# A change to a kernel

A Trainium2 kernel in Tile for eight cores. Each change is traced through the code before it is run; then its result is given, and at the end why.

## The inputs

From the reference program:

~~~python
D_MODEL = 1024
BATCH = 1
SEQ = 1024
DEPTH = 2
N_A_LAYERS = DEPTH // 2
N_B_LAYERS = DEPTH - N_A_LAYERS
A_HEADS = 16
A_HEAD_DIM = D_MODEL // A_HEADS
A_QKV_WIDTH = 3 * A_HEADS * A_HEAD_DIM
Q_BLOCK = 128
B_GROUPS = ((128, 1), (512, 4), (2048, 16))
B_N_GROUPS = len(B_GROUPS)
B_HEADS_PER_GROUP = 8
B_HEAD_DIM = 64
B_WINDOW_STEPS = 128
B_Q_WIDTH = B_N_GROUPS * B_HEADS_PER_GROUP * B_HEAD_DIM
B_OUT_WIDTH = B_HEADS_PER_GROUP * B_HEAD_DIM
B_KV_WIDTH = 2 * B_Q_WIDTH
ALIBI_TOTAL_HEADS = B_N_GROUPS * B_HEADS_PER_GROUP
D_FF = 2816
CONV_WIDTH = 3
RMS_EPS = 1e-6
kernel_name = "yoco_fox_dilated_convffn_hybrid"
_drawn_inputs = setup_float32
def setup_float32(seed: int = 0) -> dict:
    key = jax.random.key(0)
    ks = jax.random.split(key, 16)
    f32 = jnp.float32
    def nrm(k, shape, fan_in):
        return jax.random.normal(k, shape, f32) * (fan_in ** -0.5)
    def gain(k, shape):
        return 1.0 + 0.05 * jax.random.normal(k, shape, f32)
    return {
        "x": jax.random.normal(ks[0], (BATCH, SEQ, D_MODEL), f32),
        "a_w_in": nrm(ks[1], (N_A_LAYERS, D_MODEL, A_QKV_WIDTH + A_HEADS), D_MODEL),
        "a_b_f": 2.0 + 0.1 * jax.random.normal(ks[2], (N_A_LAYERS, A_HEADS), f32),
        "a_w_out": nrm(ks[3], (N_A_LAYERS, A_HEADS * A_HEAD_DIM, D_MODEL), A_HEADS * A_HEAD_DIM),
        "b_w_q": nrm(ks[4], (N_B_LAYERS, D_MODEL, B_Q_WIDTH), D_MODEL),
        "b_w_out": nrm(ks[5], (N_B_LAYERS, B_OUT_WIDTH, D_MODEL), B_OUT_WIDTH),
        "kv_norm_g": gain(ks[6], (D_MODEL,)),
        "w_kv": nrm(ks[7], (D_MODEL, B_KV_WIDTH), D_MODEL),
        "mix_norm_g": gain(ks[8], (DEPTH, D_MODEL)),
        "ffn_norm_g": gain(ks[9], (DEPTH, D_MODEL)),
        "ffn_w_up": nrm(ks[10], (DEPTH, D_MODEL, 2 * D_FF), D_MODEL),
        "ffn_conv_w": nrm(ks[11], (DEPTH, CONV_WIDTH, 2 * D_FF), CONV_WIDTH),
        "ffn_conv_b": 0.02 * jax.random.normal(ks[12], (DEPTH, 2 * D_FF), f32),
        "ffn_w_down": nrm(ks[13], (DEPTH, D_FF, D_MODEL), D_FF),
        "final_norm_g": gain(ks[14], (D_MODEL,)),
    }
def setup_float32(seed=0):
    import zlib
    import numpy as np
    out = dict(_drawn_inputs(seed))
    spreads = {}
    factors = {'kv_norm_g': 3.212, 'ffn_conv_b': 2.865}
    for name, (base, spread) in spreads.items():
        noise = np.random.default_rng([zlib.crc32(name.encode()), seed]).standard_normal(out[name].shape)
        drawn = base * np.exp(spread * noise) if base else spread * noise
        out[name] = __import__('jax').numpy.asarray(drawn.astype(out[name].dtype))
    for name, factor in factors.items():
        out[name] = (out[name] * factor).astype(out[name].dtype)
    return out
def setup_inputs():
    return {k: jnp.asarray(v).astype(jnp.bfloat16) for k, v in setup_float32(0).items()}
~~~

## The kernel

This version passes the check below. Parts that the changes do not touch are left out, as marked.

~~~python
import numpy as np
import ml_dtypes
import concourse.bass as bass
import concourse.tile as tile
from concourse import mybir
RG = [list(range(8))]
BF = mybir.dt.bfloat16
F32 = mybir.dt.float32
ACT = mybir.ActivationFunctionType
ALU = mybir.AluOpType
AX = mybir.AxisListType
NEG = -1e30
# ... lines 13 to 38 left out
def _mask_table():
# ... lines 40 to 50 left out
    for r in range(4):
        halo = j >= 4 * i + r
        cols += [halo, own1, prev1, own2, prev2]
    ok = np.concatenate(cols, axis=1)
    return np.where(ok, 0.0, NEG).astype(ml_dtypes.bfloat16)
def kernel(tc, ins, outs):
    nc = tc.nc
    out = outs[0]
    mm = nc.tensor.matmul
    V, S, G = nc.vector, nc.scalar, nc.gpsimd
    ident_d = nc.inline_tensor(np.eye(128, dtype=np.float32).astype(ml_dtypes.bfloat16), name="ident_c")
# ... lines 62 to 69 stand in the diff
    alibi_d = nc.inline_tensor(_alibi_table(), name="alibi_c")
    mask_d = nc.inline_tensor(_mask_table(), name="mask_c")
    pid = nc.partition_id(engines=[mybir.EngineType.SP, mybir.EngineType.Activation])
    from contextlib import ExitStack
    with ExitStack() as es:
        es.enter_context(tc.manual_schedule(engines={mybir.EngineType.SP, mybir.EngineType.PE, mybir.EngineType.Activation, mybir.EngineType.DVE}))
        cp = es.enter_context(tc.sbuf_pool(name="consts", bufs=1))
        wp = es.enter_context(tc.sbuf_pool(name="wts", bufs=1))
        ap_ = es.enter_context(tc.sbuf_pool(name="acts", bufs=1))
        sp = es.enter_context(tc.sbuf_pool(name="small", bufs=4))
# ... lines 80 to 90 stand in the diff
        nc.scalar.dma_start(out=gains[:, 0, :], in_=ins["mix_norm_g"][0].rearrange("(k p) -> p k", p=128))
        for t in range(1, 4):
            load_x(t)
        nc.sync.dma_start(out=w_in[:, :, 256:384], in_=wi[:, :, bass.ds(pid * 128 + 2048, 128)])
        nc.sync.dma_start(out=w_in[:, :, 384:386], in_=wi[:, :, bass.ds(pid * 2 + 3072, 2)])
        for j in range(2):
            nc.sync.dma_start(out=w_in[:, :, 128 * j:128 * j + 128], in_=wi[:, :, bass.ds(pid * 128 + 1024 * j, 128)])
        bft = cp.tile([128, 2], BF, name="bft")
# ... lines 99 to 116 stand in the diff
            cws = ins["ffn_conv_w"][l].rearrange("t (w c) -> c w t", w=2)
            cbs = ins["ffn_conv_b"][l].rearrange("(w c) -> c w", w=2)
            for ct in range(3):
                n = 128 if ct < 2 else 96
                off = pid * 352 + 128 * ct
                for w in range(2):
                    nc.sync.dma_start(out=cwb[0:n, ct, w, 0:3], in_=cws[bass.ds(off, n), w, :])
                nc.sync.dma_start(out=cwb[0:n, ct, :, 3], in_=cbs[bass.ds(off, n), :])
            wu = wp.tile([128, 8, 704], BF, name=f"w_up{l}", tag="w_up", bufs=1)
            src = ins["ffn_w_up"][l].rearrange("(k p) n -> p k n", p=128)
            for w in range(2):
# ... lines 128 to 146 stand in the diff
        lf = cp.tile([128, 8, 2], F32, name="lf")
        halo = cp.tile([128, 6, 2], BF, name="halo")
        dbl = [pp.tile([128, 1024], F32, name=f"dbl{j}") for j in range(2)]
        sgl = [pp.tile([128, 512], F32, name=f"sgl{j}") for j in range(4)]
        def pair(hd):
            return dbl[hd[1]]
        def bank(hd):
            return (dbl if hd[0] == "d" else sgl)[hd[1]][:, 0:512]
# ... lines 155 to 157 left out
        ev = {}
# ... lines 159 to 162 left out
        def add(prio, gen, at=0.0):
            g = [prio, gen, at, None, None, 0.0]
            gens.append(g)
            advance(g, None)
# ... lines 167 to 201 left out
        def run():
            while gens:
# ... lines 204 to 223 left out
                if LOG is not None:
                    LOG.append((start, c, e, g[0], g[1].__name__))
                g[2] = start + c + HOP
                g[4], g[5] = e, g[2]
                advance(g, e)
        def exch(h, dst, src, **pat):
            with tc.collective(replica_groups=RG, shared_outs=[dst], sems=1, stream=h) as cc:
# ... lines 231 to 237 stand in the diff
        for i in range(2):
            V.memset(Qa[i][64:67, :], 1.0)
# ... lines 240 to 248 stand in the diff
            yield ("pool", 0.55)
            G.tensor_tensor(rstd[:], ss[:], mhalf[:, 0:1], ALU.pow)
# ... lines 251 to 258 stand in the diff
            for k in range(8):
                nc.tensor.transpose(pt[:, 128 * k:128 * k + 128], xn[:, 128 * k:128 * k + 128], ident[:])
# ... lines 261 to 267 stand in the diff
        def g_fold(a, b, name):
            yield ("dve", 0.6)
            V.tensor_mul(w_in[:, :, a:b], w_in[:, :, a:b], gains[:, 0, :].unsqueeze(2).to_broadcast([128, 8, b - a]))
            yield ("sig", name)
        def g_vg(h):
            hs = slice(512 * h, 512 * h + 512)
            yield ("ev", "foldv")
            bk = yield ("get", "d")
            vz = pair(bk)
            for t in range(4):
                yield ("ev", ("hT0", 4 * h + t))
# ... lines 279 to 285 stand in the diff
            V.tensor_add(z[:].rearrange("p (a t) e -> p a t e", a=2), vv[:, :, :, 128:130], bft[:].unsqueeze(1).unsqueeze(1).to_broadcast([128, 2, 2, 2]))
            na = sp.tile([128, 4, 2], F32, name="na", tag=f"na{h}", bufs=1)
            V.scalar_tensor_tensor(na[:], z[:], -1.0, z[:], ALU.mult, ALU.min)
            yield ("act", 0.45)
            e = sp.tile([128, 4, 2], F32, name="e", tag=f"e{h}", bufs=1)
            S.activation(e[:], na[:], ACT.Exp)
            l1 = sp.tile([128, 4, 2], F32, name="l1", tag=f"l1{h}", bufs=1)
# ... lines 293 to 322 left out
        def g_qk(h, j):
            hs = slice(512 * h, 512 * h + 512)
            dst, sc = ((Qa, 0.125), (Ka, 1.0))[j]
            yield ("ev", f"fold{j}")
            for t in range(4):
                yield ("ev", ("hT0", 4 * h + t))
            bk = yield ("get", "any")
            p = bank(bk)
# ... lines 331 to 344 stand in the diff
            while unitsA:
                h, q, i = unitsA.pop(0)
                nk = 128 * (q + 1)
                for e in (("c", h), ("qk", h, 0), ("qk", h, 1)):
                    yield ("ev", e)
                if h == 0:
                    bk = yield ("get", "any")
# ... lines 352 to 388 left out
                for b in range(q + 1):
                    mm(o, PT[:, 128 * b:128 * b + 128], VA[:, b, 64 * i:64 * i + 64], start=(b == 0), stop=(b == q))
                yield ("put", ph)
                yield ("act", 0.2)
                osb = ap_.tile([128, 64], BF, name="osb", tag=f"osb{n}", bufs=1)
                S.activation(osb[:], o, ACT.Copy, scale=rl[:])
                yield ("pe", 0.07)
# ... lines 396 to 481 stand in the diff
            if h == 1:
                yield ("ev", ("z", l, 0, idx))
            ub = yield ("get", "ub")
            bk = yield ("get", "b")
            pw = bank(bk)[0:n, :]
# ... lines 487 to 510 stand in the diff
            yield ("dve", 0.27)
            A0 = ap_.tile([128, 512], BF, name="A0", tag=f"A0{iu}", bufs=1)
            V.tensor_scalar_mul(A0[0:n, :], u[0:n, 0:512], cw[0:n, ct, w, 0:1])
# ... lines 514 to 516 left out
            z = ap_.tile([128, 512], BF, name="zz", tag=f"z{idx}", bufs=1)
            V.tensor_add(z[0:n, :], A2[0:n, :], A1[0:n, :])
            yield ("put", uh)
            if w == 1:
# ... lines 521 to 525 left out
                th = ap_.tile([128, 512], BF, name="th", tag=f"th{it}", bufs=1)
# ... lines 527 to 532 left out
                yield ("put", ub)
                yield ("dve", 0.35)
                V.tensor_mul(th[0:n, :], th[0:n, :], z[0:n, :])
                W["th", l, h, ct] = (th, tk)
                yield ("sig", ("z", l, h, idx))
                yield ("sig", ("th", l, h, ct))
            else:
# ... lines 540 to 618 stand in the diff
            bk = yield ("get", "any")
            p = bank(bk)
# ... lines 621 to 657 stand in the diff
                h, r = unitsB.pop(0)
                for m in range(3):
                    yield ("ev", ("pB", h, m))
                QB, KB, VB, KH, masks = W["QB"], W["KB"], W["VB"], W["KH"], W["masks"]
# ... lines 662 to 738 left out
                for b, (vt, g) in enumerate(blocks):
                    mm(o, PT[:, 128 * b:128 * b + 128], VB[:, vt, 64 * g:64 * g + 64], start=(b == 0), stop=(b == nb - 1))
                yield ("put", tk)
                yield ("act", 0.2)
                osb = ap_.tile([128, 64], BF, name="osb", tag=f"osb{n}", bufs=1)
                S.activation(osb[:], o, ACT.Copy, scale=rl[:])
                yield ("pe", 0.07)
# ... lines 746 to 771 stand in the diff
            for h in range(2):
# ... lines 773 to 779 stand in the diff
            for g in range(3):
                off = pid * 64 + 512 * g
                load(wB[:, :, 64 * g:64 * g + 64], ins["b_w_q"][0].rearrange("(k p) n -> p k n", p=128)[:, :, bass.ds(off, 64)], 4)
                for e in range(2):
                    c0 = 192 + 192 * e + 64 * g
                    load(wB[:, :, c0:c0 + 64], ins["w_kv"].rearrange("(k p) n -> p k n", p=128)[:, :, bass.ds(off + 1536 * e, 64)], 4)
            yield ("sig", "wBl")
            yield ("sp", 3.0)
# ... lines 788 to 798 stand in the diff
            for g in range(3):
                nc.sync.dma_start(out=W["KB"][g][64:70, :], in_=alibi_d[bass.ds(pid, 1), g, 0:6, :].rearrange("o r n -> (o r) n"))
                nc.sync.dma_start(out=W["QB"][g][64:70, :], in_=alibi_d[bass.ds(pid, 1), g, 6:12, :].rearrange("o r n -> (o r) n"))
# ... lines 802 to 828 stand in the diff
            yield ("sig", "wB")
        W["woA"] = w_outA
        def g_cw(l, wu, cwb):
            yield ("lat", 15.0 if l == 1 else 35.0)
            yield ("dve", 0.15)
            cw = sp.tile([128, 3, 2, 4], F32, name="cw", tag="cw", bufs=2)
            V.tensor_copy(cw[:], cwb[:])
# ... lines 836 to 840 left out
        add(30, g_cw(0, *load_ffn(0)))
        def g_g32():
            yield ("dve", 0.1)
            V.tensor_copy(g32[:, 1:5, :], gains[:, 1:5, :])
        for t in range(8):
            add(2, g_norm(t), at=(2.8 + 0.8 * t if t < 4 else 7.5 + 0.8 * t))
        add(3, g_fold(256, 386, "foldv"), at=7.5)
# ... lines 848 to 853 stand in the diff
                add(5 + 10 * h, g_qk(h, j))
        for n in range(6):
            add(10, g_laneA(n))
# ... lines 857 to 863 stand in the diff
                add(24 + h + 10 * l, g_down(l, h))
            for m in (0, 2, 1):
                add(26 + h, g_projB(h, m))
            for r in range(5 if h == 0 else 4):
                add(26.5 + h, g_projV(h, r))
        add(50, g_load())
# ... lines 870 to 872 left out
~~~

## The check

Each version is built for the chip and then run in the instruction-level simulator with its race detector on. The run must end, and the outputs must be finite and agree with the reference within bounds. A version can fail by a data race, a semaphore race, a deadlock, NaN or inf, wrong values, a read of memory that it has not written, or a refusal by the build. The simulator fills memory that was never written with NaN and refuses most reads of bytes that still belong to an earlier tile. Tile gives a tile its slot at its first write; tiles of one tag take their slots in the order in which the code first writes them, while other ready work may be reordered; a deadlock over slots is found when the kernel is built. The race detector takes semaphore waits and drains, with what follows from them, as order. Queue order serves between TensorE's matmuls and transposes, except in the row-tile case below; on another engine it does not order a compute instruction's write after an earlier compute instruction's read, whatever the distance. It also counts as data races, when nothing orders them, two engines on one PSUM bank and 32-partition quadrant, reads included; two matmuls from different row tiles of one tiling mode into one bank and quadrant; and two Pool instructions in which different Q7 cores both read or both write the same 16 partitions, the cores being counted from each operand's start partition. A wait on an engine's compute instruction covers its earlier compute instructions. Most reads of SBUF or PSUM bytes last written under another tensor's name are refused, padding included.

## Change 1, to the kernel above

~~~diff
--- before.py
+++ after.py
@@ -62,8 +62,7 @@
     tri = np.tril(np.ones((128, 128), np.float32)).T
     f32c = np.concatenate(
         [-tri, -np.ones((128, 128), np.float32),
-         (np.arange(128)[:, None] % 64 == np.arange(128)[None, :] % 64).astype(np.float32) / 1024.0,
-         (np.arange(128)[:, None] % 64 == np.arange(64)[None, :]).astype(np.float32) / -1024.0], axis=1)
+         -np.eye(128, dtype=np.float32)], axis=1)
     f32c_d = nc.inline_tensor(np.ascontiguousarray(f32c), name="f32_c")
     cm_d = nc.inline_tensor(
         np.where(np.tril(np.ones((128, 128))) > 0, 0.0, NEG).astype(ml_dtypes.bfloat16), name="cmask_c")
@@ -80,11 +79,12 @@
         pp = es.enter_context(tc.psum_pool(name="psum", bufs=1))
         S.preload_act_table_set("natural_log_exp_and_others")
         ident = cp.tile([128, 128], BF, name="ident")
-        x_sb = [wp.tile([128, 1024], BF, name="x_in", tag="wd", bufs=8) for t in range(8)]
+        x_in = [ap_.tile([128, 4, 1024], BF, name="x_in", tag="gr", bufs=4) for h in range(2)]
+        x_sb = [x_in[t // 4][:, t % 4, :] for t in range(8)]
         w_in = wp.tile([128, 8, 386], BF, name="w_in", tag="wqkv")
         wi = ins["a_w_in"][0].rearrange("(k p) n -> p k n", p=128)
         def load_x(t):
-            nc.sync.dma_start(out=x_sb[t][:], in_=ins["x"][0, 128 * t:128 * t + 128, :])
+            nc.sync.dma_start(out=x_sb[t], in_=ins["x"][0, 128 * t:128 * t + 128, :])
         load_x(0)
         nc.scalar.dma_start(out=ident[:], in_=ident_d[:, :])
         gains = cp.tile([128, 5, 8], BF, name="gains")
@@ -99,18 +99,19 @@
         nc.sync.dma_start(out=bft[:], in_=ins["a_b_f"][0:1, bass.ds(pid * 2, 2)].to_broadcast([128, 2]))
         for t in range(4, 8):
             load_x(t)
-        f32t = cp.tile([128, 448], F32, name="f32t")
+        f32t = cp.tile([128, 384], F32, name="f32t")
         nc.sync.dma_start(out=f32t[:], in_=f32c_d[:, :])
-        ntri, nones, comb, nmod = f32t[:, 0:128], f32t[:, 128:256], f32t[:, 256:384], f32t[:, 384:448]
+        ntri, nones, neye = f32t[:, 0:128], f32t[:, 128:256], f32t[:, 256:384]
         cmask = cp.tile([128, 128], BF, name="cmask")
         nc.sync.dma_start(out=cmask[:], in_=cm_d[:, :])
         for j, ap in ((1, ins["ffn_norm_g"][0]), (2, ins["kv_norm_g"]), (3, ins["mix_norm_g"][1]), (4, ins["ffn_norm_g"][1])):
             nc.sync.dma_start(out=gains[:, j, :], in_=(ap if j != 2 else ins["kv_norm_g"][:]).rearrange("(k p) -> p k", p=128))
-        xr = [ap_.tile([128, 512], BF, name=f"xr{h}", tag="xr", bufs=2) for h in range(2)]
-        for h in range(2):
-            for dh in range(2):
-                nc.sync.dma_start(out=xr[h][64 * dh:64 * dh + 64, :],
-                                  in_=ins["x"][0, bass.ds(pid * 64 + 512 * h, 64), 512 * dh:512 * dh + 512])
+        xc = wp.tile([128, 8, 128], BF, name="xc")
+        nc.sync.dma_start(out=xc[:], in_=ins["x"][0].rearrange("(t p) n -> p t n", p=128)[:, :, bass.ds(pid * 128, 128)])
+        xrT = ap_.tile([128, 1024], BF, name="xrT")
+        gf16 = cp.tile([128, 1], BF, name="gf16")
+        nc.sync.dma_start(out=gf16[:], in_=ins["final_norm_g"][bass.ds(pid * 128, 128)].rearrange("(p o) -> p o", o=1))
+        gfin = cp.tile([128, 1], F32, name="gfin")
         def load_ffn(l):
             cwb = sp.tile([128, 3, 2, 4], BF, name="cwb", tag="cwb", bufs=2)
             G.memset(cwb[:], 0.0)
@@ -128,19 +129,23 @@
                 load(wu[:, :, 352 * w:352 * w + 352], src[:, :, bass.ds(pid * 352 + 2816 * w, 352)])
             return wu, cwb
         loads = []
-        def load(dst, src, depth=2):
+        marks = {}
+        def load(dst, src, depth=2, after=None):
             d = nc.sync.dma_start(out=dst, in_=src)
             if len(loads) >= depth:
                 tc.add_manual_dep(d.ins, loads[-depth].ins.name,
                                   mybir.DependencyInfo(mybir.DependencyClass.Sync, mybir.DependencyReason.DATA), reason="pace")
+            if after is not None:
+                tc.add_manual_dep(d.ins, marks[after], mybir.DependencyInfo(mybir.DependencyClass.Sync, mybir.DependencyReason.DATA), reason="late load")
             loads.append(d)
-        w_outA = wp.tile([128, 8, 1024], BF, name="w_outA", tag="wo")
-        for e in range(4):
-            load(w_outA[:, 2 * e:2 * e + 2, :], ins["a_w_out"][0, 256 * e:256 * e + 256, :].rearrange("(k p) n -> p k n", p=128))
+        w_outA = wp.tile([128, 8, 128], BF, name="w_outA")
+        load(w_outA[:], ins["a_w_out"][0].rearrange("(k p) n -> p k n", p=128)[:, :, bass.ds(pid * 128, 128)])
         epsb = cp.tile([128, 1], F32, name="epsb")
         V.memset(epsb[:], 1e-6)
         mhalf = cp.tile([128, 1], F32, name="mhalf")
         V.memset(mhalf[:], -0.5)
+        ones = cp.tile([128, 1], BF, name="ones")
+        V.memset(ones[:], 1.0)
         g32 = cp.tile([128, 5, 8], F32, name="g32")
         pre = cp.tile([128, 8, 2], F32, name="pre")
         V.memset(pre[:, 0, :], 0.0)
@@ -231,7 +236,7 @@
                 (recv,) = cc.sems
                 inc = cc.remote_dma_broadcast_einops(dst, src, remote_sem=recv, **pat)
                 cc.wait_inc(recv, inc, acquire=[dst])
-        hT0 = [[ap_.tile([128, 4, 512], BF, name="hT", tag=f"hT{j}", bufs=3) for j in range(2)] for h in range(2)]
+        hT0 = [ap_.tile([128, 8, 512], BF, name="hT", tag="hT", bufs=3) for h in range(2)]
         Qa = [ap_.tile([70, 1024], BF, name=f"Qa{i}", tag="qk", bufs=6) for i in range(2)]
         Ka = [ap_.tile([70, 1024], BF, name=f"Ka{i}", tag="qk", bufs=6) for i in range(2)]
         VA = ap_.tile([128, 8, 128], BF, name="VA", tag="vv", bufs=1)
@@ -240,9 +245,9 @@
         def g_norm(t):
             h = t // 4
             yield ("act", 1.05)
-            junk = ap_.tile([128, 1024], BF, name="junk", tag="gs", bufs=2)
+            junk = ap_.tile([128, 1024], BF, name="junk", tag="junk", bufs=2)
             ss = sp.tile([128, 1], F32, name="ss", tag=f"ss{t}", bufs=1)
-            S.activation(junk[:], x_sb[t][:], ACT.Square, scale=1.0 / 32.0, accum_out=ss[:])
+            S.activation(junk[:], x_sb[t], ACT.Square, scale=1.0 / 32.0, accum_out=ss[:])
             yield ("dve", 0.07)
             rstd = sp.tile([128, 1], F32, name="rstd", tag=f"rstd{t}", bufs=1)
             V.tensor_scalar_add(ss[:], ss[:], 1e-6)
@@ -251,8 +256,8 @@
             xh = yield ("get", "xn")
             ix = xh[1]
             yield ("dve", 0.4)
-            xn = ap_.tile([128, 1024], BF, name="xn", tag=("fa0", "fa1", "gr")[ix], bufs=(1, 1, 2)[ix])
-            V.tensor_scalar_mul(xn[:], x_sb[t][:], rstd[:])
+            xn = ap_.tile([128, 1024], BF, name="xn", tag=f"xn{ix}", bufs=1)
+            V.tensor_scalar_mul(xn[:], x_sb[t], rstd[:])
             bk = yield ("get", "any")
             yield ("pe", 0.55)
             pt = bank(bk).bitcast(BF)
@@ -261,7 +266,7 @@
             yield ("put", xh)
             for j in range(2):
                 e = yield ("any", 0.5, 0.36)
-                dst = hT0[h][j][:, :, 128 * (t % 4):128 * (t % 4) + 128]
+                dst = hT0[h][:, 4 * j:4 * j + 4, 128 * (t % 4):128 * (t % 4) + 128]
                 (S.copy if e == "act" else V.tensor_copy)(dst, pt[:, 512 * j:512 * j + 512].rearrange("p (k s) -> p k s", k=4))
             yield ("put", bk)
             yield ("sig", ("hT0", t))
@@ -279,7 +284,7 @@
                 yield ("pe", 0.56)
                 o = vz[:, 512 * (t // 2) + 130 * (t % 2):512 * (t // 2) + 130 * (t % 2) + 130]
                 for k in range(8):
-                    mm(o, hT0[h][k // 4][:, k % 4, 128 * t:128 * t + 128], w_in[:, k, 256:386], start=(k == 0), stop=(k == 7))
+                    mm(o, hT0[h][:, k, 128 * t:128 * t + 128], w_in[:, k, 256:386], start=(k == 0), stop=(k == 7))
             vv = vz[:].rearrange("p (a b) -> p a b", a=2)[:, :, 0:260].rearrange("p a (t e) -> p a t e", t=2)
             yield ("dve", 0.2)
             z = sp.tile([128, 4, 2], F32, name="z", tag=f"z{h}", bufs=1)
@@ -331,14 +336,14 @@
             for k in range(8):
                 if k % 4 == 0:
                     yield ("pe", 1.06)
-                mm(p, w_in[:, k, 128 * j:128 * j + 128], hT0[h][k // 4][:, k % 4, :], start=(k == 0), stop=(k == 7))
+                mm(p, w_in[:, k, 128 * j:128 * j + 128], hT0[h][:, k, :], start=(k == 0), stop=(k == 7))
             yield ("act", 0.5)
             S.activation(dst[0][0:64, hs], p[0:64, :], ACT.Copy, scale=sc)
             yield ("dve", 0.6)
             V.tensor_scalar_mul(dst[1][0:64, hs], p[64:128, :], sc)
             yield ("put", bk)
             yield ("sig", ("qk", h, j))
-        oT_send = [ap_.tile([128, 512], BF, name="oTs", tag="oTs", bufs=2) for h in range(2)]
+        oT_send = [[ap_.tile([128, 256], BF, name="oTs", tag=f"oTs{h}{j}", bufs=1) for j in range(2)] for h in range(2)]
         unitsA = [(h, 4 * h + q, i) for h in range(2) for q in range(4) for i in range(2)]
         left = {}
         def g_laneA(n):
@@ -396,86 +401,122 @@
                 ot = sb[64 * i:64 * i + 64, 256:384]
                 nc.tensor.transpose(ot, osb[:], ident[:])
                 yield ("dve", 0.13)
-                V.tensor_copy(oT_send[h][64 * i:64 * i + 64, 128 * (q % 4):128 * (q % 4) + 128], ot)
+                V.tensor_copy(oT_send[h][q % 4 // 2][64 * i:64 * i + 64, 128 * (q % 2):128 * (q % 2) + 128], ot)
                 yield ("put", bk)
-                left[h] = left.get(h, 8) - 1
-                if left[h] == 0:
-                    yield ("sig", ("attnA", h))
-        def g_resid(bk, r):
+                j = q % 4 // 2
+                left[h, j] = left.get((h, j), 4) - 1
+                if left[h, j] == 0:
+                    yield ("sig", ("attnA", h, j))
+        X, H, GR, W, RB, RS = {}, {}, {}, {}, {}, {}
+        def g_xr():
+            yield ("ev", ("c", 0))
+            bk = yield ("get", "b")
+            yield ("pe", 0.55)
+            pt = bank(bk).bitcast(BF)
+            for t in range(8):
+                nc.tensor.transpose(pt[:, 128 * t:128 * t + 128], xc[:, t, :], ident[:])
+            yield ("act", 0.9)
+            S.copy(xrT[:], pt)
+            yield ("put", bk)
+            yield ("dve", 0.07)
+            V.tensor_copy(gfin[:], gf16[:])
+            yield ("sig", "xrT")
+        def views(y, r, byres):
+            if byres:
+                return y.rearrange("p (r i) -> p r i", r=4), r.rearrange("p (i r) -> p r i", r=4)
+            return y, r
+        def sums(bk, sq, byres, n):
+            for t in range(n):
+                if byres and t < 4:
+                    st_ = sq.rearrange("p (i r) -> p r i", r=4)[:, t, :]
+                else:
+                    st_ = sq[:, 128 * (t if t < 4 else 3):128 * (t if t < 4 else 3) + 128]
+                mm(bank(bk)[:, t:t + 1], st_, ones[:], start=True, stop=True)
+        def rstd_of(ssa, n, h):
+            ss = sp.tile([128, 5], F32, name="ssum", tag=f"ssum{h}", bufs=2)
+            V.tensor_reduce(ss[:, 0:n], ssa[:, :, 0:n].rearrange("p r t -> p t r"), axis=AX.X, op=ALU.add)
+            return ss
+        def g_normgather(key, bk, h, res_, ybyres, byres):
+            n = 5 if byres else 4
+            y, r = views(bank(bk), res_, ybyres)
+            yield ("dve", 0.63)
+            hm = ap_.tile([128, 512], BF, name="hm", tag=f"hm{h}", bufs=1)
+            hv = views(bank(bk), hm[:], ybyres)[1]
+            V.tensor_add(hv, y, r)
+            yield ("act", 0.5)
+            sq = ap_.tile([128, 512], BF, name="sq", tag=f"sq{h}", bufs=1)
+            S.activation(sq[:], hm[:], ACT.Square)
             yield ("dve", 0.63)
             xo = ap_.tile([128, 512], F32, name="xo", tag="xo", bufs=3)
-            V.tensor_add(xo[:], bank(bk), r[:])
-            return xo
-        def g_normgather(key, xo, bk, h, natural):
-            pt = bank(bk)[:, 256:512].bitcast(BF)
-            def g_transpose():
-                yield ("ev", ("xo", key))
-                yield ("dve", 0.35)
-                xb = ap_.tile([128, 512], BF, name="xb", tag=f"xnr{h}", bufs=1)
-                V.tensor_copy(xb[:], xo[:])
-                yield ("pe", 0.28)
-                for b in range(4):
-                    nc.tensor.transpose(pt[:, 128 * b:128 * b + 128], xb[:, 128 * b:128 * b + 128], ident[:])
-                yield ("sig", ("xT", key))
-            yield ("sig", ("xo", key))
-            add(0, g_transpose())
-            yield ("act", 0.62)
-            hm = ap_.tile([128, 8, 64], BF, name="hm", tag=f"hm{h}", bufs=1)
-            ss = sp.tile([128, 1], F32, name="ss2", tag=f"ss2{h}", bufs=2)
-            S.activation(hm[:].rearrange("p k s -> p (k s)"), xo[:], ACT.Square, accum_out=ss[:])
-            yield ("dve", 0.09)
-            sd = sp.tile([128, 64], F32, name="sd", tag=f"sd{h}", bufs=1)
-            V.tensor_scalar(sd[:], nmod, ss[:], -1e-6 / 128.0, ALU.mult, ALU.add)
-            yield ("pe", 0.25)
-            ms = bank(bk)[:, 0:64]
-            mm(ms, nones, sd[:], start=True, stop=True)
-            yield ("act", 0.52)
-            rb = sp.tile([128, 64], F32, name="rb", tag=f"rb{h}", bufs=1)
-            S.activation(sd[:], ms, ACT.Ln)
-            S.activation(rb[:], sd[:], ACT.Exp, scale=-0.5)
-            yield ("ev", ("xT", key))
-            pv = pt.rearrange("p (b e s) -> p b e s", b=4, e=2)
-            for e in range(2):
-                yield ("dve", 0.33)
-                V.tensor_mul(hm[:, 4 * e:4 * e + 4, :], pv[:, :, e, :], rb[:].unsqueeze(1).to_broadcast([128, 4, 64]))
-            yield ("put", bk)
-            yield ("coll", 3.2)
-            hT = [ap_.tile([128, 4, 512] if natural else [128, 8, 4, 64], BF, name="hT", tag=f"hT{j}", bufs=3) for j in range(2)]
-            with tc.collective(replica_groups=RG, shared_outs=[hT[0][:], hT[1][:]], sems=2, stream=h) as cc:
-                incs = []
-                for j in range(2):
-                    dst = hT[j][:].rearrange("p k (R s) -> p k R s", R=8) if natural else hT[j][:]
-                    pat = "R p k s -> S p k R s" if natural else "R p k s -> S p R k s"
-                    incs.append(cc.remote_dma_broadcast_einops(dst, hm[:, 4 * j:4 * j + 4, :], remote_sem=cc.sems[j], repeat=pat))
-                for j in range(2):
-                    cc.wait_inc(cc.sems[j], incs[j], acquire=[hT[j][:]])
+            V.tensor_add(views(bank(bk), xo[:], ybyres)[1], y, r)
+            X[key] = xo[:]
+            yield ("pe", 0.3)
+            sums(bk, sq[:], byres, n)
+            yield ("dve", 0.07)
+            ssp = sp.tile([128, 5], F32, name="ssp", tag=f"ssp{h}", bufs=1)
+            V.tensor_copy(ssp[:, 0:n], bank(bk)[:, 0:n])
+            yield ("coll", 1.9)
+            hT = ap_.tile([128, 8, 512], BF, name="hT", tag="hT", bufs=3)
+            ssa = sp.tile([128, 8, 5], F32, name="ssa", tag=f"ssa{h}", bufs=1)
+            with tc.collective(replica_groups=RG, shared_outs=[hT[:], ssa[:]], sems=2, stream=h) as cc:
+                i0 = cc.remote_dma_broadcast_einops(hT[:], hm[:], remote_sem=cc.sems[0], repeat="R p s -> S p R s")
+                i1 = cc.remote_dma_broadcast_einops(ssa[:, :, 0:5], ssp[:, 0:5], remote_sem=cc.sems[1], repeat="R p s -> S p R s")
+                cc.wait_inc(cc.sems[0], i0, acquire=[hT[:]])
+                cc.wait_inc(cc.sems[1], i1, acquire=[ssa[:]])
+            H[key] = hT
+            def g_rb():
+                yield ("ev", ("hU", key))
+                yield ("lat", 0.5)
+                yield ("dve", 0.15)
+                ss = rstd_of(ssa, n, h)
+                yield ("act", 0.45)
+                S.activation(ss[:, 0:n], ss[:, 0:n], ACT.Ln, scale=1.0 / 1024.0, bias=epsb[:])
+                S.activation(ss[:, 0:n], ss[:, 0:n], ACT.Exp, scale=-0.5)
+                RS[key] = ss
+                yield ("dve", 0.62)
+                dg = ap_.tile([128, 4, 128], F32, name="dg", tag="dg", bufs=2)
+                V.tensor_mul(dg[:], neye.unsqueeze(1).to_broadcast([128, 4, 128]), ss[:, 0:4].unsqueeze(2).to_broadcast([128, 4, 128]))
+                yield ("pe", 1.0)
+                mm(bank(bk), nones, dg[:].rearrange("p t s -> p (t s)"), start=True, stop=True)
+                yield ("act", 0.5)
+                rb = ap_.tile([128, 512], F32, name="rb", tag=f"rb{h}", bufs=1)
+                S.copy(rb[:], bank(bk))
+                RB[key] = rb
+                yield ("put", bk)
+                yield ("sig", ("rb", key))
+            add(0, g_rb())
             yield ("lat", 0.4)
-            return hT
-        X, H, GR, W = {}, {}, {}, {}
+            yield ("sig", ("hU", key))
         def g_mix(st, h, src, w_out, np_, res_):
-            yield ("ev", (("attnA", "attnB")[st], h))
-            yield ("coll", 0.6)
-            oa = ap_.tile([np_, 8, 64], BF, name="oa", tag="oa", bufs=2)
-            exch(h, oa[:], src[h][:].rearrange("p (r s) -> p r s", r=8), rearrange="R p S s -> S p R s")
-            yield ("lat", 1.6)
-            if st == 1:
-                yield ("ev", "w_outB")
-            bk = yield ("get", "any")
-            y = bank(bk)
-            w = W[w_out]
-            for R in range(8):
-                if R % 4 == 0:
-                    yield ("pe", 1.06)
-                for e in range(2):
-                    mm(y[64 * e:64 * e + 64, :], oa[:, R, :], w[0:np_, R, 512 * e:512 * e + 512], start=(R == 0), stop=(R == 7))
-            X[2 * st, h] = yield from g_resid(bk, res_(h))
+            got = {}
+            def g_piece(j):
+                yield ("ev", (("attnA", "attnB")[st], h, j))
+                yield ("coll", 1.6 if st == 0 else 0.9)
+                oa = ap_.tile([np_, 8, 256], BF, name="oa", tag="oa", bufs=3)
+                exch(h, oa[:], src[h][j][:], repeat="R p s -> S p R s")
+                yield ("lat", 1.4)
+                if st == 1:
+                    yield ("ev", "w_outB")
+                else:
+                    yield ("ev", "xrT")
+                if "bk" not in got:
+                    got["bk"] = yield ("get", "any")
+                y = bank(got["bk"])
+                w = W[w_out]
+                yield ("pe", 1.3)
+                for R in range(8):
+                    mm(y[:, 256 * j:256 * j + 256], w[0:np_, R, :], oa[:, R, :], start=(R == 0), stop=(R == 7))
+                yield ("sig", ("mixp", st, h, j))
+            for j in range(2):
+                add(0, g_piece(j))
+            for j in range(2):
+                yield ("ev", ("mixp", st, h, j))
             yield ("sig", ("mixed", st, h))
-            H[2 * st, h] = yield from g_normgather((st, h), X[2 * st, h], bk, h, False)
-            yield ("sig", ("hU", st, h))
-        def g_up(l, h, ct, w, gs):
+            yield from g_normgather((2 * st, h), got["bk"], h, res_(h), st == 1, False)
+        def g_up(l, h, ct, w):
             n = 128 if ct < 2 else 96
             idx = ct * 2 + w
-            yield ("ev", ("hU", l, h))
+            yield ("ev", ("hU", (2 * l, h)))
             yield ("ev", ("w_up", l))
             hT = H[2 * l, h]
             wu, cw = W["w_up", l]
@@ -487,24 +528,26 @@
             for k in range(8):
                 if k % 4 == 0:
                     yield ("pe", 1.06)
-                mm(pw, wu[:, k, 352 * w + 128 * ct:352 * w + 128 * ct + n], hT[k // 4][:, :, k % 4, :], start=(k == 0), stop=(k == 7))
+                mm(pw, wu[:, k, 352 * w + 128 * ct:352 * w + 128 * ct + n], hT[:, k, :], start=(k == 0), stop=(k == 7))
+            yield ("ev", ("rb", (2 * l, h)))
+            rb = RB[2 * l, h]
             uh = yield ("get", "u")
             iu = uh[1]
-            yield ("act", 0.5)
+            yield ("dve", 0.6)
             u = ap_.tile([128, 514], BF, name="u", tag=f"u{iu}", bufs=1)
             if h == 0:
                 G.memset(u[0:n, 0:2], 0.0)
             else:
                 G.tensor_copy(u[0:n, 0:2], halo[0:n, idx, :])
-            S.activation(u[0:n, 2:514], pw, ACT.Copy)
-            if h == 0:
-                G.tensor_copy(halo[0:n, idx, :], u[0:n, 512:514])
-            yield ("act", 0.68)
-            A2 = ap_.tile([128, 512], BF, name="A2", tag=f"A2{iu}", bufs=1)
-            S.activation(A2[0:n, :], pw, ACT.Identity, scale=cw[0:n, ct, w, 2:3], bias=cw[0:n, ct, w, 3:4])
+            V.tensor_mul(u[0:n, 2:514], pw, rb[0:n, :])
             if w == 0:
                 yield ("put", bk)
                 yield ("put", ub)
+            if h == 0:
+                G.tensor_copy(halo[0:n, idx, :], u[0:n, 512:514])
+            yield ("act", 0.5)
+            A2 = ap_.tile([128, 512], BF, name="A2", tag=f"A2{iu}", bufs=1)
+            S.activation(A2[0:n, :], u[0:n, 2:514], ACT.Identity, scale=cw[0:n, ct, w, 2:3], bias=cw[0:n, ct, w, 3:4])
             yield ("dve", 0.27)
             A1 = ap_.tile([128, 512], BF, name="A1", tag=f"A1{iu}", bufs=1)
             V.tensor_scalar_mul(A1[0:n, :], u[0:n, 1:513], cw[0:n, ct, w, 1:2])
@@ -540,79 +583,97 @@
                 yield ("ev", ("th", l, h, ct))
                 th, tk = W["th", l, h, ct]
                 yield ("dve", 0.35)
-                V.tensor_mul(gs[0:n, :, ct, :], th[0:n, :].rearrange("p (r s) -> p r s", r=8), z[0:n, :].rearrange("p (r s) -> p r s", r=8))
+                gs = ap_.tile([128, 512], BF, name="gs", tag="gs", bufs=4)
+                V.tensor_mul(gs[0:n, :], th[0:n, :], z[0:n, :])
+                W["gs", l, h, ct] = gs
                 yield ("put", tk)
                 yield ("sig", ("z", l, h, idx))
                 yield ("sig", ("g", l, h, ct))
         def g_ffn(l, h, prio):
-            yield ("ev", ("hU", l, h))
-            gs = ap_.tile([128, 8, 3, 64], BF, name="gs", tag="gs", bufs=2)
-            G.memset(gs[96:128, :, 2, :], 0.0)
+            yield ("ev", ("hU", (2 * l, h)))
             for j, (ct, w) in enumerate(((0, 1), (0, 0), (1, 1), (2, 1), (1, 0), (2, 0))):
-                add(prio + 0.05 * j, g_up(l, h, ct, w, gs))
+                add(prio + 0.05 * j, g_up(l, h, ct, w))
             for ct in range(3):
+                n = 128 if ct < 2 else 96
                 yield ("ev", ("g", l, h, ct))
-            yield ("coll", 1.5)
-            gr = ap_.tile([128, 8, 3, 64], BF, name="gr", tag="gr", bufs=2)
-            exch(h, gr[:], gs[:], rearrange="R p S c s -> S p R c s")
-            GR[l, h] = gr
-            yield ("lat", 1.6)
-            yield ("sig", ("gr", l, h))
+                yield ("coll", 2.9 if ct < 2 else 2.2)
+                gr = ap_.tile([128, 8, 512], BF, name="gr", tag="gr", bufs=4)
+                exch(h, gr[0:n], W["gs", l, h, ct][0:n, :], repeat="R p s -> S p R s")
+                GR[l, h, ct] = gr
+                yield ("lat", 1.5)
+                yield ("sig", ("gr", l, h, ct))
         def g_down(l, h):
-            yield ("ev", ("gr", l, h))
+            yield ("ev", ("gr", l, h, 0))
             yield ("ev", ("wd", l))
-            gr, wd = GR[l, h], W["wd", l]
+            wd = W["wd", l]
             bk = yield ("get", "any")
             y = bank(bk)
-            for R in range(8):
-                yield ("pe", 0.8)
-                for ct in range(3):
-                    n = 128 if ct < 2 else 96
-                    for e in range(2):
-                        mm(y[64 * e:64 * e + 64, :], gr[0:n, R, ct, :], wd[R][0:n, ct, 512 * e:512 * e + 512],
-                           start=(R == 0 and ct == 0), stop=(R == 7 and ct == 2))
+            for ct in range(3):
+                yield ("ev", ("gr", l, h, ct))
+                gr = GR[l, h, ct]
+                n = 128 if ct < 2 else 96
+                for R in range(8):
+                    if R % 4 == 0:
+                        yield ("pe", 1.06)
+                    mm(y, wd[0:n, R, ct, :], gr[0:n, R, :], start=(R == 0 and ct == 0), stop=(R == 7 and ct == 2))
             yield ("sig", ("down", l, h))
             add(0, g_after_down(l, h, bk))
         def g_after_down(l, h, bk):
             yield ("ev", ("down", l, h))
-            xo = yield from g_resid(bk, X[2 * l, h])
-            X[2 * l + 1, h] = xo
             if l == 0:
-                H[1, h] = yield from g_normgather(("B", h), xo, bk, h, True)
-                yield ("sig", ("hB", h))
+                yield from g_normgather((1, h), bk, h, X[0, h], False, True)
                 return
-            yield ("act", 0.62)
-            fo = ap_.tile([128, 512], BF, name="fo", tag=f"xnr{h}", bufs=1)
-            ss = sp.tile([128, 1], F32, name="ss2", tag=f"ss2{h}", bufs=2)
-            S.activation(fo[:], xo[:], ACT.Square, accum_out=ss[:])
-            yield ("pe", 0.25)
-            tp = bank(bk)[:, 0:1]
-            mm(tp, comb, ss[:], start=True, stop=True)
-            yield ("act", 0.45)
-            rstd = sp.tile([128, 1], F32, name="rstd2", tag=f"rstd2{h}", bufs=2)
-            S.activation(ss[:], tp, ACT.Ln, bias=epsb[:])
-            S.activation(rstd[:], ss[:], ACT.Exp, scale=-0.5)
+            yield ("dve", 0.63)
+            xo = ap_.tile([128, 512], F32, name="xo", tag="xo", bufs=3)
+            V.tensor_add(xo[:], bank(bk), X[2, h])
+            yield ("act", 0.5)
+            sq = ap_.tile([128, 512], BF, name="sq", tag=f"sq{h}", bufs=1)
+            S.activation(sq[:], xo[:], ACT.Square)
+            yield ("dve", 0.35)
+            xg = ap_.tile([128, 512], BF, name="hm", tag=f"hm{h}", bufs=1)
+            V.tensor_scalar_mul(xg[:], xo[:], gfin[:])
+            yield ("pe", 0.55)
+            pt = bank(bk)[:, 256:512].bitcast(BF)
+            for t in range(4):
+                nc.tensor.transpose(pt[:, 128 * t:128 * t + 128], xg[:, 128 * t:128 * t + 128], ident[:])
+            sums(bk, sq[:], False, 4)
+            fo = ap_.tile([128, 512], BF, name="fo", tag="fo", bufs=2)
+            yield ("dve", 0.35)
+            V.tensor_copy(fo[:], pt)
+            yield ("dve", 0.07)
+            ssp = sp.tile([128, 5], F32, name="ssp", tag=f"ssp{h}", bufs=1)
+            V.tensor_copy(ssp[:, 0:4], bank(bk)[:, 0:4])
             yield ("put", bk)
-            for j in range(2):
-                yield ("dve", 0.36)
-                c = slice(256 * j, 256 * j + 256)
-                V.scalar_tensor_tensor(fo[:, c], xo[:, c], rstd[:], W["gfin"][:, c], ALU.mult, ALU.mult)
-            fa = [ap_.tile([128, 8, 256], BF, name="fa", tag=f"fa{j}", bufs=1) for j in range(2)]
             yield ("coll", 3.2)
-            with tc.collective(replica_groups=RG, shared_outs=[fa[0][:], fa[1][:]], sems=2, stream=h) as cc:
-                incs = [cc.remote_dma_broadcast_einops(fa[j][:], fo[:, 256 * j:256 * j + 256], remote_sem=cc.sems[j], repeat="R p n -> S p R n") for j in range(2)]
+            fa = [ap_.tile([128, 8, 2, 128], BF, name="fa", tag="gr", bufs=4) for j in range(2)]
+            ssa = sp.tile([128, 8, 5], F32, name="ssa", tag=f"ssa{h}", bufs=1)
+            with tc.collective(replica_groups=RG, shared_outs=[ssa[:], fa[0][:], fa[1][:]], sems=3, stream=h) as cc:
+                incs = [cc.remote_dma_broadcast_einops(ssa[:, :, 0:5], ssp[:, 0:5], remote_sem=cc.sems[2], repeat="R p s -> S p R s")]
+                incs = [cc.remote_dma_broadcast_einops(fa[j][:], fo[:, 256 * j:256 * j + 256].rearrange("p (t c) -> p t c", t=2), remote_sem=cc.sems[j], repeat="R p t c -> S p R t c") for j in range(2)] + incs
+                cc.wait_inc(cc.sems[2], incs[2], acquire=[ssa[:]])
                 for j in range(2):
                     cc.wait_inc(cc.sems[j], incs[j], acquire=[fa[j][:]])
-            for j in range(2):
-                yield ("sp", 1.0)
-                for e in range(2):
-                    (nc.scalar if e == 1 and h == 1 else nc.sync).dma_start(
-                        out=out[0, 512 * h:512 * h + 512, 512 * e + 256 * j:512 * e + 256 * j + 256].rearrange("(R j) n -> j R n", R=8),
-                        in_=fa[j][64 * e:64 * e + 64, :, :])
+            yield ("dve", 0.15)
+            ss = rstd_of(ssa, 4, h)
+            yield ("act", 0.45)
+            S.activation(ss[:, 0:4], ss[:, 0:4], ACT.Ln, scale=1.0 / 1024.0, bias=epsb[:])
+            S.activation(ss[:, 0:4], ss[:, 0:4], ACT.Exp, scale=-0.5)
+            ob = ap_.tile([128, 4, 1024], BF, name="ob", tag="hT", bufs=3)
+            for t in range(4):
+                e = yield ("any", 0.95, 0.6)
+                src = fa[t // 2][:, :, t % 2, :]
+                dst = ob[:, t, :].rearrange("p (R c) -> p R c", R=8)
+                if e == "act":
+                    S.activation(dst, src, ACT.Copy, scale=ss[:, t:t + 1])
+                else:
+                    V.tensor_scalar_mul(dst, src, ss[:, t:t + 1])
+                yield ("sp", 0.5)
+                r0 = 512 * h + 128 * t
+                (nc.scalar if t % 2 == 1 and h == 1 else nc.sync).dma_start(out=out[0, r0:r0 + 128, :], in_=ob[:, t, :])
         def g_projB(h, m):
-            yield ("ev", ("hB", h))
+            yield ("ev", ("hU", (1, h)))
             yield ("ev", "wB")
-            hp = [t[:].rearrange("p k (i r) -> p k r i", r=4) for t in H[1, h]]
+            hp = H[1, h][:].rearrange("p k (i r) -> p k r i", r=4)
             hs = slice(512 * h, 512 * h + 512)
             QB, KB, wB = W["QB"], W["KB"], W["wB"]
             dst = [QB[0], QB[1], QB[2], KB[0], KB[1], KB[2]]
@@ -621,37 +682,40 @@
             for k in range(8):
                 if k % 4 == 0:
                     yield ("pe", 1.06)
-                mm(p, wB[:, k, 128 * m:128 * m + 128], hp[k // 4][:, k % 4, :, :], start=(k == 0), stop=(k == 7))
-            yield ("act", 0.5)
-            S.activation(dst[2 * m][0:64, hs], p[0:64, :], ACT.Copy, scale=0.125 if m < 2 else 1.0)
-            e = yield ("any", 0.5, 0.6)
-            sc = 0.125 if m == 0 else 1.0
-            if e == "act":
-                S.activation(dst[2 * m + 1][0:64, hs], p[64:128, :], ACT.Copy, scale=sc)
-            else:
-                V.tensor_scalar_mul(dst[2 * m + 1][0:64, hs], p[64:128, :], sc)
+                mm(p, wB[:, k, 128 * m:128 * m + 128], hp[:, k, :, :], start=(k == 0), stop=(k == 7))
+            yield ("ev", ("rb", (1, h)))
+            rb = RB[1, h]
+            for e in range(2):
+                yield ("dve", 0.6)
+                V.tensor_mul(dst[2 * m + e][0:64, hs], p[64 * e:64 * e + 64, :], rb[64 * e:64 * e + 64, :])
             yield ("put", bk)
             yield ("sig", ("pB", h, m))
         def g_projV(h, r):
-            yield ("ev", ("hB", h))
+            yield ("ev", ("hU", (1, h)))
             yield ("ev", "wB")
             hT, wB, VB = H[1, h], W["wB"], W["VB"]
-            hp = [t[:].rearrange("p k (i r) -> p k r i", r=4) for t in hT]
+            hp = hT[:].rearrange("p k (i r) -> p k r i", r=4)
             bk = yield ("get", "any")
             yield ("pe", 0.8 if r < 4 else 0.3)
             p = bank(bk)
             n = 192 if r < 4 else 64
             for k in range(8):
-                mm(p[:, 0:n], hp[k // 4][:, k % 4, r, :] if r < 4 else hT[k // 4][:, k % 4, 384:512], wB[:, k, 384:384 + n], start=(k == 0), stop=(k == 7))
-            e = yield ("any", 0.23, 0.26)
-            (S.copy if e == "act" else V.tensor_copy)(VB[:, 4 * h + r if r < 4 else 8, 0:n], p[:, 0:n])
+                mm(p[:, 0:n], hp[:, k, r, :] if r < 4 else hT[:, k, 384:512], wB[:, k, 384:384 + n], start=(k == 0), stop=(k == 7))
+            yield ("ev", ("rb", (1, h)))
+            sc = RS[1, h][:, r:r + 1]
+            vo = VB[:, 4 * h + r if r < 4 else 8, 0:n]
+            e = yield ("any", 0.27, 0.26)
+            if e == "act":
+                S.activation(vo, p[:, 0:n], ACT.Copy, scale=sc)
+            else:
+                V.tensor_scalar_mul(vo, p[:, 0:n], sc)
             yield ("put", bk)
             if r == 4:
                 yield ("ev", ("pB", 0, 1))
                 yield ("dve", 0.2)
                 V.tensor_copy(W["KH"][:].rearrange("p (i r) -> p r i", r=4), W["KB"][0][0:70, 0:512].rearrange("p (r i) -> p r i", r=4)[:, :, 96:128])
             yield ("sig", ("pV", h, r))
-        oB_send = [ap_.tile([64, 512], BF, name="oBs", tag="oBs", bufs=2) for h in range(2)]
+        oB_send = [[ap_.tile([64, 256], BF, name="oBs", tag=f"oBs{h}{j}", bufs=1) for j in range(2)] for h in range(2)]
         unitsB = [(h, r) for h in range(2) for r in range(4)]
         def g_laneB(n):
             while unitsB:
@@ -746,26 +810,23 @@
                 ot = sb[0:64, 256:384]
                 nc.tensor.transpose(ot, osb[:], ident[:])
                 yield ("dve", 0.13)
-                V.tensor_copy(oB_send[h][:].rearrange("p (i r) -> p r i", r=4)[:, r, :], ot)
+                V.tensor_copy(oB_send[h][r // 2][:, 128 * (r % 2):128 * (r % 2) + 128], ot)
                 yield ("put", bk)
-                left["B", h] = left.get(("B", h), 4) - 1
-                if left["B", h] == 0:
-                    yield ("sig", ("attnB", h))
+                j = r // 2
+                left["B", h, j] = left.get(("B", h, j), 2) - 1
+                if left["B", h, j] == 0:
+                    yield ("sig", ("attnB", h, j))
         def g_load():
             yield ("ev", ("hT0", 7))
-            wd = []
             for l in range(2):
                 if l == 1:
-                    yield ("ev", ("hB", 1))
                     yield ("ev", "w_up1 issued")
-                    wd = []
-                for R in range(8):
-                    yield ("sp", 2.2)
-                    c = wp.tile([128, 3, 1024], BF, name="wd", tag="wd", bufs=8)
-                    r0 = 352 * R
-                    load(c[:, 0:2, :], ins["ffn_w_down"][l, r0:r0 + 256, :].rearrange("(t p) n -> p t n", p=128))
-                    load(c[0:96, 2, :], ins["ffn_w_down"][l, r0 + 256:r0 + 352, :])
-                    wd.append(c)
+                yield ("sp", 5.0)
+                wd = wp.tile([128, 8, 3, 128], BF, name="wd", tag="wd", bufs=2)
+                src = ins["ffn_w_down"][l].rearrange("(R c) n -> c R n", R=8)
+                for ct in range(3):
+                    n = 128 if ct < 2 else 96
+                    load(wd[0:n, :, ct, :], src[128 * ct:128 * ct + n, :, bass.ds(pid * 128, 128)])
                 W["wd", l] = wd
                 yield ("sig", ("wd", l))
         def g_loadB():
@@ -773,7 +834,7 @@
                 yield ("ev", ("c", h))
                 yield ("ev", ("qk", h, 0))
                 yield ("ev", ("qk", h, 1))
-            yield ("ev", ("hU", 0, 1))
+            yield ("ev", ("wd", 0))
             yield ("sp", 8.0)
             wB = wp.tile([128, 8, 576], BF, name="wB", tag="wqkv")
             W["wB"] = wB
@@ -788,11 +849,9 @@
             masks = cp.tile([128, 29, 128], BF, name="masks")
             W["masks"] = masks
             load(masks[:], mask_d[:, :].rearrange("p (b n) -> p b n", b=29))
-            W["gfin"] = cp.tile([128, 512], BF, name="gfin")
-            for e in range(2):
-                nc.sync.dma_start(out=W["gfin"][64 * e:64 * e + 64, :], in_=ins["final_norm_g"][512 * e:512 * e + 512].unsqueeze(0).to_broadcast([64, 512]))
-            yield ("ev", ("attnA", 0))
-            yield ("ev", ("attnA", 1))
+            for h in range(2):
+                for j in range(2):
+                    yield ("ev", ("attnA", h, j))
             yield ("sp", 2.0)
             W["QB"] = [ap_.tile([70, 1024], BF, name=f"QB{g}", tag="qk", bufs=6) for g in range(3)]
             W["KB"] = [ap_.tile([70, 1024], BF, name=f"KB{g}", tag="qk", bufs=6) for g in range(3)]
@@ -802,27 +861,24 @@
             W["VB"] = ap_.tile([128, 9, 192], BF, name="VB", tag="vv", bufs=1)
             W["KH"] = ap_.tile([70, 128], BF, name="KH", tag="KH", bufs=1)
             yield ("sig", "wBl2")
-            yield ("ev", ("mixed", 0, 1))
-            yield ("sp", 3.5)
-            wo = wp.tile([128, 8, 1024], BF, name="w_outB", tag="wo")
+            yield ("sp", 1.0)
+            wo = wp.tile([64, 8, 128], BF, name="w_outB")
             W["woB"] = wo
-            for e in range(2):
-                load(wo[0:64, 4 * e:4 * e + 4, :], ins["b_w_out"][0, 256 * e:256 * e + 256, :].rearrange("(r p) n -> p r n", p=64))
+            load(wo[:], ins["b_w_out"][0].rearrange("(r p) n -> p r n", p=64)[:, :, bass.ds(pid * 128, 128)])
             yield ("sig", "w_outB")
             for ct in range(3):
                 yield ("ev", ("g", 0, 1, ct))
-            yield ("ev", ("hB", 0))
             yield ("sp", 5.5)
             wu1 = load_ffn(1)
             yield ("sig", "w_up1 issued")
             yield from g_cw(1, *wu1)
         def g_foldB():
             yield ("ev", "wBl")
-            yield ("lat", 2.0)
+            yield ("lat", 4.0)
             wB = W["wB"]
             for k in range(8):
                 yield ("dve", 0.12)
-                V.tensor_scalar_mul(wB[:, k, 0:192], wB[:, k, 0:192], g32[:, 3, k:k + 1])
+                V.tensor_scalar(wB[:, k, 0:192], wB[:, k, 0:192], g32[:, 3, k:k + 1], 0.125, ALU.mult, ALU.mult)
                 yield ("dve", 0.17)
                 V.tensor_scalar_mul(wB[:, k, 192:576], wB[:, k, 192:576], g32[:, 2, k:k + 1])
             yield ("ev", "wBl2")
@@ -848,6 +904,7 @@
         add(3, g_fold(0, 128, "fold0"), at=9.0)
         add(3, g_fold(128, 256, "fold1"), at=10.5)
         add(9, g_g32(), at=25.0)
+        add(8, g_xr())
         for h in range(2):
             add(4 + 10 * h, g_vg(h))
             for j in range(2):
@@ -857,7 +914,7 @@
         for n in range(4):
             add(10, g_laneB(n))
         for h in range(2):
-            add(0, g_mix(0, h, oT_send, "woA", 128, lambda h: xr[h]))
+            add(0, g_mix(0, h, oT_send, "woA", 128, lambda h: xrT[:, 512 * h:512 * h + 512]))
             add(0, g_mix(1, h, oB_send, "woB", 64, lambda h: X[1, h]))
             for l in range(2):
                 add(20 + h + 10 * l, g_ffn(l, h, 20 + h + 10 * l))
~~~

### Trace

1. Hunks in order.
- Constants: `comb` and `nmod` go; `neye` = -I. f32t becomes [128,384] F32.
- `x_in`: two [128,4,1024] tiles on tag "gr" (bufs 4).
- `xr` goes; `xc`, `xrT`, `gf16`, `gfin` arrive.
- `load` gains `after`/`marks`; `w_outA` shrinks to [128,8,128]; `ones` is added.
- `hT0` becomes one [128,8,512] tile per h, tag "hT" bufs 3. `junk` and `xn` get own tags.
- `oT_send` is split in two pieces with signals ("attnA", h, j).
- New `g_xr`, `views`, `sums`, `rstd_of`, `g_normgather` (`hm`, `sq`, `xo`, `ssp`, `ssa`, `dg`, `rb`), and `g_mix` in pieces.
- `g_up` multiplies by `rb`; `gs` and `gr` are per ct; `g_down` uses a column slice; the final norm and store are rewritten with `fa` on "gr" and `ob` on "hT".
- projB/projV scale by `rb`/`RS`; `oB_send` is split; `wd`, `wo` and the waits in g_load/g_loadB change; `g_foldB` folds in 0.125.

2. Constants. `neye` = f32t[:, 256:384] and the concatenation is 128+128+128 = 384 columns. `mm(bank(bk), nones, dg)` gives sum over p of (-1)(-I[p,s])ss[p,t] = ss[s,t] on every partition. The sign is right, and 512 fp32 fill exactly one bank.

3. `x_in` and tag "gr". Slot order: x_in 0, x_in 1, gr(0,0,0), gr(0,0,1), then gr(0,0,2) into slot 0. Slot 0 frees after the `g_norm` reads of tiles 0 to 3, which precede attention. Sizes: 4*1024*2 = 8192 bytes and 8*512*2 = 8192 bytes. Growth is offset by the removal of eight 6 KiB `wd` tiles and two 16 KiB-wide output weights, so no space sum is needed.

4. Later "gr" slots: gr(0,1,1) takes the slot of gr(0,0,0), read by `g_down(0,0)`. Could its collective be emitted first and block Pool, on which `g_up` puts the halo copies? `add(24 + h + 10 * l, g_down(l, h))` against ups at 21 leaves that to the scheduler, whose lines are left out. This stays an open risk.

5. `xrT` path. `xc[:, t, :]` holds x rows 128t.. and this core's 128 columns; eight bf16 transposes fill 1024 bf16 = 2 KiB, one bank. `S.copy(xrT[:], pt)` writes all 1024 columns, and pieces wait `("ev", "xrT")`. `gfin` is written from `gf16` before "xrT" is signalled. Closed.

6. `g_mix` pieces. `mm(y[:, 256 * j:...], w[0:np_, R, :], oa[:, R, :], start=(R == 0)...)`: R = 0, 3, 7 run with no yield between, so the two column groups are never open together. The Trainium skill's PSUM page says a first matmul clears the bits of the whole bank, not its data; piece 0 is finished by then. The test `if "bk" not in got` before a yield would double-allocate only if both pieces waited for a bank at the same time. Piece 1 depends on later attention units, so that is possible but not shown.

7. Column orders. For stage B the pieces arrive by residue; `views` pairs y as (r i) with the residual as (i r), and `hm`, `xo` are written through the same (i r) view, so storage is natural. For key (1,h), `byres` sums t = 0..3 over strided residues and t = 4 over columns 384:512, which agrees with projV's r = 4 operand. `rb` is then in (r i) order, as the projB output is.

8. PSUM use inside `g_normgather`. Both adds read the bank on DVE before `sums` writes columns 0..n-1. Each `mm(bank(bk)[:, t:t + 1], st_, ones[:], start=True, stop=True)` is a one-matmul group, so clearing bits does no harm. `ssp` reads the columns before `dg`'s product overwrites the bank.

9. Contents of `ssp`. The tile is `sp.tile([128, 5], F32, name="ssp", tag=f"ssp{h}", bufs=1)`, and the only writer here is `V.tensor_copy(ssp[:, 0:n], bank(bk)[:, 0:n])`, with `n = 5 if byres else 4`. The first call for each h is from `g_mix(0, h, ...)`: `yield from g_normgather((2 * st, h), got["bk"], h, res_(h), st == 1, False)`, so byres is False and n = 4. Columns 0..3 are written, bytes 0..15 of each partition's 20.

10. Who reads column 4? `cc.remote_dma_broadcast_einops(ssa[:, :, 0:5], ssp[:, 0:5], ...)` reads five columns whatever n is. Bytes 16..19 of every partition are in the source. Does a memset cover them? No memset names `ssp`, which appears only in `g_normgather` and `g_after_down`. The tag ssp{h} is new, with a single slot, and this is its first tile, so no earlier `ssp` wrote column 4 either. The n = 5 calls come later, for keys (1,h). The source is therefore unwritten at the first exchange.

11. Does the consumer matter? `rstd_of` reads `ssa[:, :, 0:n]` with n = 4, so column 4 never enters arithmetic and no output value depends on it. The broadcast's read is nevertheless of bytes the kernel has not written, which the check counts as a failure. The same appears in `g_after_down`, where `ssp[:, 0:4]` is written and `ssp[:, 0:5]` is sent; there the bytes would belong to an earlier `ssp` tile of key (2,h).

12. Remaining places. `g_up`: `u[:, 2:514]` is written by DVE before `A2` reads it; `rb` waits on ("rb", key). Removing the `gs` memset is matched by `gr[0:n]`, `wd[0:n]` with n = 96 for ct 2. `wd[0:n, R, ct, :]` takes rows 352R+128ct.., as the source view "(R c) n -> c R n" gives. `tensor_mul` in projB has one PSUM and one SBUF input, which is legal. `marks` is never indexed because `after` stays None. In `g_foldB`, 0.125 covers columns 0:192, the Q part, replacing the scale at evacuation.

13. Final store. `fo` holds xg transposed, rows as positions; `ob[:, t, :]` viewed (R c) takes fa[t//2][:, :, t%2, :], and `ss[:, t:t+1]` is per row. Both shapes are [128,8,128]. No fault in values.

14. Weighing. The open slot-order and bank-request risks depend on lines left out. The four unwritten bytes per partition in `ssp` are met on every schedule, at the first normalisation exchange, on every core. The forecast is a refusal for reading unwritten memory. Should the transfer instead carry the NaN fill along unnoticed, it would stay in unused columns, and the version would run on.

Verdict before the run: it reads memory that it has not written, or goes out of bounds (chance of passing: 12 in 100).

### Result

The version read memory that it had not written, or went out of bounds.

~~~text
concourse.bass_interp.WorkerFailure: Worker process crashed during simulation: 3 (exit code 1), 4 (exit code 1)
Worker 3 raised RuntimeError: Attempt to read data for sbuf tensor ssp_908 (id: 180) accessed memory that's partially uninitialized
(The other workers' errors are in this exception's `raised`, and on stderr.)
~~~

## Trying a fix

Steps 9 to 11 found this fault: `ssp_908` (id 180) is a tile of `ssp`, and "partially uninitialized" is its column 4. Workers 3 and 4 crashed, and worker 3's error is the one printed. Step 11's second place, in `g_after_down`, is mended too.

~~~diff
--- before.py
+++ after.py
@@ -455,4 +455,6 @@
             yield ("dve", 0.07)
             ssp = sp.tile([128, 5], F32, name="ssp", tag=f"ssp{h}", bufs=1)
+            if n < 5:
+                V.memset(ssp[:, n:5], 0.0)
             V.tensor_copy(ssp[:, 0:n], bank(bk)[:, 0:n])
             yield ("coll", 1.9)
@@ -643,4 +645,5 @@
             yield ("dve", 0.07)
             ssp = sp.tile([128, 5], F32, name="ssp", tag=f"ssp{h}", bufs=1)
+            V.memset(ssp[:, 4:5], 0.0)
             V.tensor_copy(ssp[:, 0:4], bank(bk)[:, 0:4])
             yield ("put", bk)
~~~

Each `ssp` tile now has all five columns written under its own name before it is sent, and Tile makes the send wait for both writes. `rstd_of` still sums only the first `n` columns, so no value changes. No space is added. The first exchange hid everything after it: the "gr" slot order, the bank request shared by two pieces in `g_mix`, and the final gather may still fail. That leaves moderate confidence. Chance of passing: 66 in 100.

The patched version passed the check.

The run confirms that with column 4 of `ssp` zeroed at both places the check passes; the patched version was not run on a chip. The patch removes the refused read: every sent byte is written first. By the code it changes no value that is used, so it only satisfies the check. It keeps the five-column send and adds a small VectorE write. Sending only the columns written, `0:n` and `0:4`, should by the code mend the same two places. The hunk in `g_after_down` was not tested alone. The slot and bank doubts in the forecast did not come true. The try was wrong that the first exchange hid the "gr" slot order: a deadlock over slots is found when the kernel is built, and the failing version had been built and was being simulated. The bank request of `g_mix(0, h)` comes before the `ssp` exchange of the same `h`, not after it.

## Why change 1 failed

The rule that decides the case is that most reads of memory never written are refused, this send's included, whether or not the value is used. It comes from the check and the message. Before the change nothing needed protecting: `ssp` did not exist, and each core normalised from its own `ss`. On a chip the extra column would be stray bits in `ssa` column 4, which `rstd_of` does not read where `n` is 4; by the code only the checker objects.

The trace in hindsight. The forecast was right, for the real cause; steps 9 and 10 decided it. Step 11 is false in "the bytes would belong to an earlier `ssp` tile of key (2,h)": key (2,h) has `byres` False and writes columns 0..3, so in the failing version column 4 was last written for key (1,h), where n is 5. Step 3 is false in "two 16 KiB-wide output weights" as an offset: both used tag "wo" in a pool with `bufs=1`, one 16 KiB slot. Its eight `wd` tiles are no full offset either, since two `wd` slots of the same 6 KiB remain. The doubts of steps 4 and 6 rested on left-out scheduler lines; the patched version keeps those lines, so under the simulator neither stops the kernel.

To carry over. When a tile is sized for the largest case and filled to a variable width such as `0:n`, check that every read of it, sends in collectives included, takes only columns that were written, even where the consumer ignores the rest: narrow the read or fill the remainder.
